# Two-layer transformer trunk with pooled mixing, windowed attention and gated FFN

A Trainium2 kernel in Tile, and a series of changes to it. Each change is traced through the code, then its result is given.

The kernel takes 1040 positions through two layers in two column chunks, the second layer giving the last 1024: a pooling mixer and a gated feed-forward, then windowed attention with sinks and a second feed-forward. Most float32 operands are split into a high and a low F32R part, and PE sums their products in PSUM. PE runs in program order under `tc.manual_schedule`; Tile orders the other engines by data dependences and gives each tile a slot of its tag. In the attention phase `q_proj` and `kv_proj` write query and key parts into `q` and `KK`. For each of 32 blocks, `scores` runs `AHEAD` = 2 blocks early, `probs_t` transposes the probabilities and `weighted` multiplies by `V`, while `fill` resumes projection generators in between.

## The inputs

The reference program's inputs, by name, type and shape:

~~~text
x: float32 [1, 1024, 1024]
meta_tokens: float32 [16, 1024]
norm_mix_pre: float32 [2, 1024]
norm_mix_post: float32 [2, 1024]
norm_ffn_pre: float32 [2, 1024]
norm_ffn_post: float32 [2, 1024]
pool_w: float32 [1, 4, 256, 256]
pool_scale: float32 [1, 1024]
kv_norm: float32 [1024]
w_k: float32 [1024, 128]
b_k: float32 [128]
w_v: float32 [1024, 128]
b_v: float32 [128]
w_q: float32 [1, 1024, 1024]
b_q: float32 [1, 1024]
w_o: float32 [1, 1024, 1024]
b_o: float32 [1, 1024]
sinks: float32 [1, 16]
rel_bias: float32 [32, 16]
w_gate_up: float32 [2, 1024, 5632]
w_down: float32 [2, 2816, 1024]
~~~

## The kernel

This version passes the check below. Parts that the changes do not touch are left out, as marked.

~~~python
import math
from contextlib import ExitStack
import concourse.bass as bass
import concourse.tile as tile
from concourse import mybir
from concourse.masks import make_identity
from concourse._compat import with_exitstack
F32 = mybir.dt.float32
F32R = mybir.dt.float32r
AF = mybir.ActivationFunctionType
ALU = mybir.AluOpType
P = 128
D = 1024
NK = D // P
L = 1040
NMETA = 16
DFF = 2816
NF = DFF // P
NH = 16
EPS = 1e-6
NEG = -1.0e30
WINDOWS = (2, 4, 8, 16)
CA = ((0, 528, 264), (528, 512, 512))
CB = ((16, 512, 512), (528, 512, 512))
C3 = float(3.0 * 2.0 ** (-2.0 / 3.0))
LNA = float(math.log(2.0) / -3.0)
(V_PRE0, V_POST0, V_FPRE0, V_FPOST0, V_KV, V_PRE1, V_POST1, V_FPRE1, V_FPOST1,
 V_SCALE, V_BO, V_BQ) = (8 * i for i in range(12))
V_BK, V_BV, V_SINK, NV = 96, 97, 98, 114
EW = 368
E_FROM, E_TO = 112, 256
BW = 240
WARM = 38
BASES = (0, 240, 480, 720, 800)
SQ_BUFS = 3
TAIL_POOL = ((0, 2, 4, 6), (0, 2, 4, 6), (1, 4))
TAIL_SUMMED = (8, 0)
TAIL_LAG = (1, 5, 0)
TAIL_AHEAD = (0, 0, 1)
SQUARE_DVE = ((0, 1),)
LO_POOL = ((1, 1), (2, 1))
MBAND_ENG = 'vggg'
TAIL = (slice(0, 256), slice(256, 512))
Q_FIRST = (12, 12)
ON_DVE = ("S2", "A22")
AHEAD = 2
FILL = (0.6, 3.8, 0.4)
FILL_S = 2.0
FILL_0 = (2.0, 4.0)
@with_exitstack
def trunk(ctx, tc, x_tok, x_ch, w_gu, w_dn, w_qkv, w_o, w_pool, vecs, bias, band, mband, out):
    nc = tc.nc
    PSUM = bass.MemoryType.PSUM
    cnt = [0]
    def name(s):
        cnt[0] += 1
        return f"{s}_{cnt[0]}"
    def pool(nm, bufs, side="left", space=None):
        kw = {} if space is None else {"space": space}
        if space is None:
            kw["side"] = side
        return tc.tile_pool(name=nm, bufs=bufs, reuse_waits="tile", **kw)
    dram = ctx.enter_context(tc.tile_pool(name="dram", bufs=1, space=bass.MemoryType.DRAM))
# ... lines 64 to 66 left out
    rawp = ctx.enter_context(pool("rawp", 2))
    tmp = ctx.enter_context(pool("tmp", 2))
    xlp = ctx.enter_context(pool("xlp", 3))
    nrp = ctx.enter_context(pool("nrp", 1))
    ctx.enter_context(tc.manual_schedule(engines={nc.tensor.engine}))
    xs, actd, held_d = {}, {}, {}
    for st in range(3):
        for c in range(2):
            xs[st, c] = dram.tile([P, NK, CA[c][1]], F32, name=f"xs{st}{c}")
    for layer, ch in enumerate((CA, CB)):
        for c in range(2):
            actd[layer, c] = dram.tile([P, NF, ch[c][1]], F32, name=f"act{layer}{c}")
        held_d[layer] = dram.tile([P, Q_FIRST[layer], 2, ch[0][1]], F32, name=f"held{layer}")
    vec = const.tile([P, NV], F32, name="vec")
    nc.sync.dma_start(vec, vecs)
    nvec = const.tile([P, NV], F32, name="nvec")
    nc.vector.tensor_scalar(nvec, vec, -1.0, None, op0=ALU.mult)
    ones = const.tile([P, P], F32, name="ones")
    nc.vector.memset(ones, 1.0 / D)
    ident = const.tile([P, P], F32, name="ident")
    make_identity(nc, ident)
    epsb = const.tile([P, 1], F32, name="epsb")
    nc.vector.memset(epsb, EPS)
    lnab = const.tile([P, 1], F32, name="lnab")
# ... lines 91 to 93 left out
    def step():
        try:
            passed.append(next(background[0]))
        except StopIteration:
            background.pop(0)
            passed.clear()
    def tick(k=1):
        for _ in range(k):
            if background:
                step()
    def drain(mark=None):
        while background and (mark is None or mark not in passed):
            step()
    def push(gen):
        background.append(gen)
        return gen
    def drain_to(gen):
        while any(g is gen for g in background):
            step()
    def lnexp_table(after):
        ld = nc.scalar.preload_act_table_set("natural_log_exp_and_others")
        if after is not None:
            tc.add_manual_dep(ld.ins, after.ins.name,
                              mybir.DependencyInfo(mybir.DependencyClass.NoSync, mybir.DependencyReason.DATA),
                              reason="table for the norm")
        return ld
    def banks_of(newbank, n, s):
        return [(newbank()[:, :s], slice(i, i + s)) for i in range(0, n, s)]
    def mm3(ps, wh, wl, xh, xl, first, last):
        for a, b, st, sp in ((wh, xh, first, False), (wh, xl, False, False), (wl, xh, False, last)):
            for t, sl in ps:
                nc.tensor.matmul(t, a, b[:, sl], start=st, stop=sp)
    def split(hi, lo, src, eng=None):
        nc.scalar.copy(hi, src)
        (eng or nc.vector).tensor_tensor(lo, src, hi.bitcast(F32), op=ALU.subtract)
    def load_w(src, gain=None, pl=None, tag="w8", eng=None):
        w = (pl or wp).tile([P, 2, 1024], F32R, tag=tag, name=name("w8"))
        raw = rawp.tile([P, 1024], F32, tag="raw", name=name("raw"))
        nc.sync.dma_start(raw, src)
        if gain is not None:
            k = gain.shape[-1]
            v = raw.rearrange("p (k n) -> p k n", k=k)
            nc.gpsimd.tensor_tensor(v, v, gain.unsqueeze(2).to_broadcast([P, k, 1024 // k]), op=ALU.mult)
        split(w[:, 0], w[:, 1], raw, eng or nc.gpsimd)
        return w
    def rstd(msrc, n, h, dst, after):
        l = tmp.tile([P, n], F32, tag="sq", name=name("l"), bufs=SQ_BUFS)
        with tc.issue_after(lnexp_table(after).ins):
            for m, sl in msrc:
                nc.scalar.activation(l[:, sl], m, AF.Ln, bias=epsb)
            nc.scalar.activation(l, l, AF.Exp, bias=lnab, scale=-0.5)
        for m, sl in msrc:
            nc.vector.scalar_tensor_tensor(out=h[:, sl], in0=m, scalar=EPS, in1=l[:, sl], op0=ALU.add, op1=ALU.mult)
        nc.vector.tensor_tensor(h, h, l, op=ALU.mult)
        nc.vector.scalar_tensor_tensor(out=dst, in0=h, scalar=-C3, in1=l, op0=ALU.add, op1=ALU.mult)
    def mean_bc(ps, src, first=True, last=True):
        for t, sl in ps:
            mi = nc.tensor.matmul(t, ones, src[:, sl], start=first, stop=last)
        return mi
    class Squares:
        def __init__(self, n, s, newbank, eng=None, summed=None):
            self.n, self.s, self.newbank, self.eng = n, s, newbank, eng
            self.summed = (NK if summed is None else summed) if eng is not None else 0
            self.acc = tmp.tile([P, n], F32, tag="acc", name=name("acc"))
            self.k, self.wait, self.ps = 0, [], None
        def add(self, src):
            if self.summed and self.k == 0:
                nc.scalar.activation(self.acc, src, AF.Square)
            else:
                q = tmp.tile([P, self.n], F32, tag="sq", name=name("sq"), bufs=SQ_BUFS)
# ... lines 164 to 171 left out
        def start(self):
            if self.ps is None:
                self.ps = banks_of(self.newbank, self.n, self.s)
                if self.summed:
                    self.mi = mean_bc(self.ps, self.acc, True, self.summed == NK)
        def pop(self):
            self.start()
            q, k = self.wait.pop(0)
            self.mi = mean_bc(self.ps, q, k == 0, k == NK - 1)
        def mean(self):
            self.start()
            while self.wait:
                self.pop()
            return self.ps, self.mi, self.acc
    def whole(hi, lo):
        return lambda m: (hi[:, m], lo[:, m])
    def halves(t0, t1):
        return lambda m: ((t0, t1)[m // 4][:, m % 4], (t0, t1)[m // 4][:, 4 + m % 4])
# ... lines 190 to 205 left out
    def follow(ins, prev):
        if prev is not None:
            tc.add_manual_dep(ins.ins, prev.ins.name,
                              mybir.DependencyInfo(mybir.DependencyClass.NoSync, mybir.DependencyReason.DATA),
                              reason="order of the blocks")
    def post_norm(sq, lag, y, cols, gpost, xsrc, xdst, pre_nr=None, nr_out=None, dst=None, gpre=None,
# ... lines 212 to 216 left out
        R = nrp.tile([P, n], F32, tag="R", name=name("R"))
# ... lines 218 to 253 left out
        for z in range(NK):
            k, i = divmod(z, 2)
            m = pairs[k][i]
            if i == 0:
                if res is None:
                    xl[k] = xlp.tile([P, 2, n], F32, tag="xl", name=name("xl"))
# ... lines 260 to 281 left out
    def combine(k, x, gpre, n, X, x0):
        n0 = x0.shape[-1]
        g1 = xlp.tile([P, 2, n0], F32, tag="xl", name=name("g1"))
        g0 = xlp.tile([P, 2, n0], F32, tag="xl", name=name("g0"))
# ... lines 286 to 292 left out
        def out(w, src):
            split(X[w][:, k], X[w][:, 4 + k], src)
# ... lines 295 to 303 left out
    def load_x(dst, src, n, gpre, hi_eng="a"):
        for m in range(NK):
            if m % 2 == 0:
                xl = xlp.tile([P, 2, n], F32, tag="xl", name=name("xl"))
                nc.sync.dma_start(xl, src[:, m:m + 2])
            split_x(dst, m, xl[:, m % 2], gpre, hi_eng)
            yield
    def newbig(n, dt=F32R):
        return big.tile([P, NK, n], dt, tag="big", name=name("big"))
    def nr_tile(store, c, n):
        def f():
            store[c] = nrp.tile([P, n], F32, tag=f"nr{c}", name=name("nr"))
            return store[c]
        return f
    def gate_up(layer, chunks, X, nr, bank, extra, before, finish):
# ... lines 319 to 321 left out
        ring = [wp.tile([P, 2, 2, 512], F32R, tag="w8", name=name("ring")) for _ in range(4)]
        slots = [t[:, i] for t in ring for i in range(2)]
        def sv(t):
            return t[:, :n0].rearrange("p (a b) -> p a b", a=ns)
        def prod(b, w, x, first):
            for k in range(4):
                for z, (i, j) in enumerate(((0, 0), (0, 1), (1, 0))):
                    for a in range(ns):
                        nc.tensor.matmul(b[:, a, :s], w[:, i, k * P:k * P + P], X[x][:, 4 * j + k, a * s:a * s + s],
                                         start=first and k == 0 and z == 0, stop=k == 3 and z == 2,
                                         skip_group_check=not first)
                if k % 2:
                    tick()
        def raw_block(q, k2):
            raw = rawp.tile([P, 1024], F32, tag="raw", name=name("raw"))
            nc.sync.dma_start(raw, w_gu[layer, q, k2])
            return raw
        def gate0(b, t):
            nc.vector.tensor_tensor(sv(t), b[:, :, :s], sv(nr[0]), op=ALU.mult)
            nc.scalar.activation(t, t, AF.Silu, scale=-1.0)
# ... lines 342 to 344 left out
        def fetch(q, k2):
            if q < NF:
                if q % 2 == 0:
                    held_raw[q, k2] = raw_block(q, k2)
                else:
                    held_raw[q, k2] = more[:, k2]
                    nc.sync.dma_start(more[:, k2], w_gu[layer, q, k2])
        def raws(q):
            Q = blocks[q]
            if Q.w is None:
                G, U = held_raw.pop((q, 0)), held_raw.pop((q, 1))
                s1, s2 = (tmp.tile([P, 512], F32, tag="sq", name=name(x), bufs=SQ_BUFS) for x in ("s1", "s2"))
                A11, A12, A21, A22 = G[:, :512], G[:, 512:], U[:, :512], U[:, 512:]
                v(s1, A21, A22, op=ALU.add)
                v(A21, A11, A21, op=ALU.subtract)
                v(s2, A22, A21, op=ALU.subtract)
                Q.w = {"A11": A11, "A12": A12, "A22": A22, "S1": s1, "S2": s2, "S3": A21}
            return Q.w
        def operand(q, what):
            src = what() if callable(what) else raws(q)["S2" if what == "S4" else what]
            w = slots[count[0] % len(slots)]
            count[0] += 1
            split(w[:, 0], w[:, 1], src, nc.vector if what in ON_DVE else nc.gpsimd)
            if what == "S2":
                v(src, raws(q)["A12"], src, op=ALU.subtract)
            if what == ("A12" if q >= nfirst else "S2"):
                fetch(q + 2, 0)
            elif what == "A22":
                fetch(q + 2, 1)
            return w
        v = nc.vector.tensor_tensor
        count = [0]
        def run(jobs):
            ready = []
            for t, (_, _, job) in enumerate(jobs):
                while len(ready) < min(len(jobs), t + len(slots) - 1):
                    q, what, _ = jobs[len(ready)]
                    ready.append(operand(q, what))
                job(ready[t])
        def first(qs):
            jobs = []
            def p1(q):
                def job(w):
                    Q = blocks[q] = Block()
                    Q.b = bank()
                    prod(Q.b, w, "B11", True)
                    Q.s1 = tmp.tile([P, n0], F32, tag="tmp", name=name("s1"))
                    nc.scalar.copy(sv(Q.s1), Q.b[:, :, :s])
                    nc.sync.dma_start(held_d[layer][:, q, 0], Q.s1)
                return job
            def p2(q):
                def job(w):
                    Q = blocks[q]
                    prod(Q.b, w, "B21", False)
                    if q == 0:
                        finish()
                    t0 = tmp.tile([P, n0], F32, tag="tmp", name=name("t0"))
                    gate0(Q.b, t0)
                    nc.sync.dma_start(held_d[layer][:, q, 1], t0)
                return job
# ... lines 405 to 410 left out
            def weights(t):
                if t % 2 == 0:
                    pair[0] = rawp.tile([P, 2, 512], F32, tag="raw", name=name("raw"))
                    for i in range(2):
                        q, half, _ = jobs[t + i]
                        nc.sync.dma_start(pair[0][:, i], w_gu[layer, q, 0, :, 512 * half:512 * half + 512])
                return pair[0][:, t % 2]
            return [(q, lambda t=t: weights(t), job) for t, (q, half, job) in enumerate(jobs)]
        def steps(q):
            Q = blocks[q] = Block()
            Q.w, full = None, q >= Q_FIRST[layer]
            def held():
                Q.st = xlp.tile([P, 2, n0], F32, tag="xl", name=name("st"))
                Q.s1, Q.t0 = Q.st[:, 0], Q.st[:, 1]
            def p6(w):
                if not full:
                    held()
                    nc.sync.dma_start(Q.st, held_d[layer][:, q])
                Q.u2 = tmp.tile([P, n0], F32, tag="acc", name=name("u2"))
                Q.u3 = tmp.tile([P, n0], F32, tag="tmp", name=name("u3"))
                Q.b2 = bank()
                prod(Q.b2, w, "T2", True)
                v(sv(Q.u2), Q.b2[:, :, :s], sv(Q.s1), op=ALU.add)
            def p1(w):
                held()
                Q.b1 = bank()
                prod(Q.b1, w, "B11", True)
                nc.scalar.copy(sv(Q.s1), Q.b1[:, :, :s])
            def p2(w):
                prod(Q.b1, w, "B21", False)
                gate0(Q.b1, Q.t0)
            def p5(w):
                Q.b3 = bank()
                prod(Q.b3, w, "T1", True)
                v(sv(Q.u3), Q.b3[:, :, :s], sv(Q.u3), op=ALU.add)
            def p7(w):
                prod(Q.b2, w, "T3", False)
                v(sv(Q.u3), Q.b2[:, :, :s], sv(Q.s1), op=ALU.add)
            def p4(w):
                prod(Q.b2, w, "T4", False)
                v(sv(Q.s1), Q.b2[:, :, :s], sv(Q.s1), op=ALU.add)
                v(Q.s1, Q.s1, Q.t0, op=ALU.mult)
                nc.sync.dma_start(ad[0][:, q], Q.s1)
            def p3(w):
                prod(Q.b3, w, "B22", False)
                v(sv(Q.u2), Q.b3[:, :, :s], sv(Q.u2), op=ALU.add)
                t1, a1 = Q.u2[:, :n1], Q.u3[:, :n1]
                nc.gpsimd.tensor_tensor(t1, t1, nr[1], op=ALU.mult)
                nc.scalar.activation(t1, t1, AF.Silu, scale=-1.0)
                v(a1, a1, t1, op=ALU.mult)
                nc.sync.dma_start(ad[1][:, q], a1)
# ... lines 462 to 472 left out
        more = wp.tile([P, 2, 1024], F32, tag="w8", name=name("more"))
# ... lines 474 to 485 left out
    def down(layer, chunks, passes, newd, wd, a2, ar, done):
        z = [0]
        def wt():
            z[0] += 1
            return (wd if z[0] % 3 == 0 else wp).tile([P, 2, 1024], F32R, tag="w8", name=name("w8"))
        for c, cols, ms, late, latek in passes:
# ... lines 492 to 494 left out
            def mm(m, k):
                if m not in held:
                    held[m] = banks_of(newd, n, s)
                a, w = kept[k]
                o = (m - ms[0]) * P
                mm3(held[m], w[:, 0, o:o + P], w[:, 1, o:o + P], a[:, 0], a[:, 1], k == 0, k == NF - 1)
            for k in range(NF):
                nw = len(ms) * P
                w = wt()
                raw = rawp.tile([P, nw], F32, tag="raw", name=name("raw"))
                nc.sync.dma_start(raw, w_dn[layer, k * P:(k + 1) * P, ms[0] * P:ms[0] * P + nw])
                split(w[:, 0, :nw], w[:, 1, :nw], raw, nc.gpsimd)
                a = a2.tile([P, 2, n], F32R, tag="a2", name=name("a2"))
                at = ar.tile([P, n], F32, tag="ar", name=name("ar"))
# ... lines 509 to 523 left out
    def newbank():
        return cur["bank"]()
    y1p = pool("y1A", 1, "right")
    y1pool = y1p.__enter__()
    with pool("y0A", 1, "right") as y0pool, pool("wdA", 2, "right") as wd, pool("actA", 2) as actp, \
            pool("ppaA", 4, space=PSUM) as ppa, pool("ppdA", 4, space=PSUM) as ppd:
        def newa():
            return ppa.tile([P, 512], F32, tag="a", name=name("a"))
        def newd():
            return ppd.tile([P, 512], F32, tag="d", name=name("d"))
# ... lines 534 to 538 left out
        E = actp.tile([P, 4, EW], F32R, tag="act", name="E")
        nb = 4 * (E_TO - E_FROM)
        first = y0pool.tile([P, nb + 2048], F32, tag="y", name="first")
# ... lines 542 to 544 left out
        E0 = xlp.tile([P, 4, BW], F32R, tag="xl", name="E0")
        nc.vector.memset(E0.bitcast(F32), 0.0)
        xta = y1pool.tile([P, 4, 1024], F32, tag="y", name="xta")
        M, xb, xt, ph, plo = [], {}, {}, {}, {}
        def token_load(i, h):
            k = 2 * i + h
            t0 = BASES[i] - NMETA + P * h
            xt[i, h] = raw = xta[:, k % 6] if k % 6 < 4 else xtb[:, k % 6 - 4]
            if t0 < 0:
                nc.vector.memset(raw[:NMETA], 0.0)
                nc.sync.dma_start(raw[NMETA:], x_tok[:P - NMETA, :])
            else:
                nc.sync.dma_start(raw, x_tok[t0:t0 + P, :])
        def token_block(i, h):
            xb[i, h] = (wd if i == 0 else wp).tile([P, 2, 1024], F32R, tag="w8", name=name("xr"))
            hi, lo = xb[i, h][:, 0], xb[i, h][:, 1]
            raw = xt[i, h]
            sc = const.tile([P, 4], F32, tag="sc", name=name("sc"), bufs=4)
# ... lines 563 to 581 left out
        def band_window(i, ticks=False):
# ... lines 583 to 585 left out
            for cb in range(NK):
# ... lines 587 to 602 left out
                if ticks:
                    tick()
        def pool_linear(c, ph, plo, y, wps, sq):
            _, n, s = CA[c]
            for m in range(NK):
# ... lines 608 to 621 left out
        for q in range(2):
            mf = xlp.tile([32, 2, 2, BW], F32, tag="xl", name=name("mf"))
            nc.sync.dma_start(mf, mband[:, 2 * q:2 * q + 2])
            for g in range(2):
                mr = tmp.tile([32, 2, BW], F32R, tag=("tmp", "acc")[q], name=name("mr"))
# ... lines 627 to 654 left out
        y0 = y0pool.tile([P, NK, 528], F32, tag="y", name="yp0")
        sq = Squares(528, 264, newa, nc.gpsimd)
        pool_linear(0, ph[0], plo[0], y0, wps, sq)
        X = {"B11": newbig(528), "B21": newbig(528)}
# ... lines 659 to 663 left out
        y1 = y1pool.tile([P, NK, 512], F32, tag="y", name="yp1")
# ... lines 665 to 668 left out
    with pool("x2A", 1, "right") as p2, pool("x1A", 1, "right") as p1, pool("x3A", 1, "right") as p3, \
            pool("pguA", 4, space=PSUM) as pgu:
        def bank_a():
            return pgu.tile([P, 2, 512], F32, tag="g", name=name("g"))
        cur["bank"] = lambda: bank_a()[:, 0]
        for t, pl in (("T2", p2), ("T1", p1), ("T3", p3)):
            X[t] = pl.tile([P, NK, 528], F32R, tag="x", name=name(t))
# ... lines 676 to 678 left out
        gate_up(0, CA, X, nr, bank_a, lambda: y1pool.tile([P, 4096], F32R, tag="y", name="extra"),
                lambda: None, lambda: drain_to(chain[0]))
    y1p.__exit__(None, None, None)
    with pool("arA", 3, "right") as ar, pool("a2A", 4, "right") as a2, pool("wdA2", 2, "right") as wd, \
            pool("pdnA", 8, space=PSUM) as pdn:
        def newd():
            return pdn.tile([P, 512], F32, tag="d", name=name("d"))
# ... lines 686 to 709 left out
        down(0, CA, ((0, slice(0, 528), range(4), 0, 1), (0, slice(0, 528), range(4, 8), 0, 1),
                     (1, slice(0, 512), range(8), 2, 3)), newd, wd, a2, ar, done_a)
        drain("x")
    wpb = []
    with pool("wdB", 2, "right") as wd, pool("wpb", 1, "right") as wpb_, pool("att", 2) as att, pool("pp_mm", 3, space=PSUM) as pp_mm, pool("pp_o", 1, space=PSUM) as pp_o, \
# ... lines 715 to 717 left out
        def bank(tag):
            return banks[tag].tile([P, 512], F32, tag=tag, name=name(tag))
        def spare(z):
            return wpb[0] if z else wp
        def newmm():
            return bank("mm")
        def newt():
            return bank("t")
        cur["bank"] = newt
        sqa[1].newbank = newmm
        background.append(post_norm(sqa[1], 2, ya_ffn[1], slice(0, 512), V_FPOST0, xs[0, 1], xs[1, 1], nr[1],
                                    nr_tile(nra, 1, 512), lag2=6))
        KK = big.tile([P, 2, 2, L], F32R, tag="big", name="KK")
        V = att.tile([P, 2, 2, 6 * P], F32R, tag="V", name="V", bufs=1)
        w_order = []
        def w_load():
            if w_order:
                src, g = w_order.pop(0)
                w_ahead.append(load_w(src, None if g is None else vec[:, g:g + NK], wd))
        def w_next():
            w = w_ahead.pop(0)
            w_load()
            return w
        def kv_evac(c, which, i, ps):
            t0, n, s = CA[c]
            sl = slice(i * s, (i + 1) * s)
            gsl = slice(t0 + i * s, t0 + (i + 1) * s)
            if which == 0:
                t = tmp.tile([P, s], F32, tag="tmp", name=name("kt"))
                nc.vector.tensor_tensor(t, ps, nra[c][:, sl], op=ALU.mult)
                nc.vector.tensor_scalar(t, t, nvec[:, V_BK:V_BK + 1], 0.125, op0=ALU.add, op1=ALU.mult)
                for kv in range(2):
                    src = t[64 * kv:64 * kv + 64]
                    own = KK[64 * kv:64 * kv + 64, kv, 0, gsl]
                    nc.scalar.copy(own, src)
                    nc.scalar.copy(KK[64 - 64 * kv:128 - 64 * kv, kv, 0, gsl], src)
                    for q in range(2):
                        nc.vector.tensor_tensor(KK[64 * q:64 * q + 64, kv, 1, gsl], src, own.bitcast(F32),
                                                op=ALU.subtract)
            else:
                if i == 0:
                    vts[c] = att.tile([P, n], F32, tag="vt", name=name("vt"), bufs=1)
                vT = vts[c]
                nc.vector.tensor_tensor(vT[:, sl], ps, nra[c][:, sl], op=ALU.mult)
                nc.scalar.activation(vT[:, sl], vT[:, sl], AF.Identity, scale=-1.0, bias=vec[:, V_BV:V_BV + 1])
        def kv_proj(c):
            t0, n, s = CA[c]
            hi, lo = xa[c]
            held = []
            for which in range(2):
                w = kvw[c, which] if c == 0 else w_next()
                for i in range(n // s):
                    sl = slice(i * s, (i + 1) * s)
                    ps = bank("s" if c == 0 and which == 0 else "mm")[:, :s]
                    for k in range(NK):
                        mm3([(ps, slice(0, s))], w[:, 0, k * P:(k + 1) * P], w[:, 1, k * P:(k + 1) * P],
                            hi[:, k, sl], lo[:, k, sl], k == 0, k == NK - 1)
                        if c == 0 and (2 * which + i, k) == (1, 1):
# ... lines 776 to 779 left out
                    while held and c in nra:
                        kv_evac(*held.pop(0))
                    yield 12 * s * 0.00042
        vts = {}
        def v_block(c, j):
            a = 0 if j == 0 else NMETA + P * (j - 1)
            rows = NMETA if j == 0 else P
            r = 64 + P * (j % 5)
            ps = bank("t")
            nc.tensor.transpose(ps[:rows, :P], vts[c][:, a - CA[c][0]:a - CA[c][0] + rows], ident)
            pv = ps[:rows, :P].rearrange("p (k d) -> p k d", k=2)
            hv = V[:rows, :, 0, r:r + 64]
            nc.scalar.copy(hv, pv)
            nc.vector.tensor_tensor(V[:rows, :, 1, r:r + 64], pv, hv.bitcast(F32), op=ALU.subtract)
        units = [(c, hg) for c in range(2) for hg in range(4)]
        nu = len(units)
        qs, os_, ya, bs, st, sqo = {}, {}, {}, {}, {}, {}
        def q_proj(u):
            c, hg = units[u]
            hi, lo = xa[c]
            o = NMETA if c == 0 else 0
            sl = slice(o, o + 512)
            q = None
            for j in range(2):
                w = w_next()
                ps = bank("mm")
                for k in range(NK):
                    mm3([(ps, slice(0, 512))], w[:, 0, k * P:(k + 1) * P], w[:, 1, k * P:(k + 1) * P], hi[:, k, sl],
                        lo[:, k, sl], k == 0, k == NK - 1)
                    if k % 2 and k < NK - 1:
                        yield 1.28
                t = tmp.tile([P, 512], F32, tag="tmp", name=name("qt"))
                nc.vector.tensor_tensor(t, ps, nra[c][:, sl], op=ALU.mult)
                if q is None:
                    qs[u] = q = spare(u in (2, 4, 6)).tile([P, 4, 512], F32R, tag="w8", name=name("qs"))
                m = 2 * hg + j
                for e in range(2):
                    hs, ls = slice(64 * e, 64 * e + 64), slice(64 - 64 * e, 128 - 64 * e)
                    nb = nvec[hs, V_BQ + m:V_BQ + m + 1]
                    nc.scalar.activation(q[hs, 2 * j + e], t[hs], AF.Identity, bias=nb)
                    nc.vector.scalar_tensor_tensor(out=q[ls, 2 * j + e], in0=t[hs], scalar=nb,
                                                   in1=q[hs, 2 * j + e].bitcast(F32), op0=ALU.add, op1=ALU.subtract)
                yield 1.28
        def o_proj(u):
            c, hg = units[u]
            if hg == 0:
                ya[c] = newbig(512, F32)
            o, y = os_[u], ya[c]
            if hg == 3:
                sqo[c] = Squares(512, 512, newmm, nc.vector)
            for half in range(2):
                w = w_next()
                for i in range(4):
                    m = 4 * half + i
                    ps = bank("mm")
                    for j in range(2):
                        ws = slice((4 * j + i) * P, (4 * j + i + 1) * P)
                        mm3([(ps, slice(0, 512))], w[:, 0, ws], w[:, 1, ws], o[:, 0, j], o[:, 1, j], j == 0, j == 1)
                    if hg == 0:
                        nc.scalar.activation(y[:, m], ps, AF.Identity, bias=vec[:, V_BO + m:V_BO + m + 1])
                    else:
                        nc.vector.tensor_tensor(y[:, m], ps, y[:, m], op=ALU.add)
                    if hg == 3:
                        sqo[c].add(y[:, m])
                    yield 1.28
            if u == 3:
                background.append(post_norm(sqo[0], 2, ya[0], slice(0, 512), V_POST1, *res[0], None,
                                            nr_tile(nr, 0, 512), lag2=20))
        def window(blk):
            u, b = divmod(blk, 4)
            c, hg = units[u]
            g = 4 * c + b
            q0 = NMETA + P * g
            w0, nw = (0, 144) if g == 0 else (q0 - P, 256)
            return u, b, c, hg, g, w0, nw
        def scores(blk):
            u, b, c, hg, g, w0, nw = window(blk)
            kv = hg // 2
            q, bt = qs[u], bs[u]
            p = att.tile([P, 4, 257], F32, tag="p", name=name("p"), bufs=AHEAD + 1)
            sm = att.tile([P, 3, 4], F32, tag="sm", name=name("sm"), bufs=4)
            nm, su, ri = (sm[:, i] for i in range(3))
            nsk = nvec[:, V_SINK + 4 * hg:V_SINK + 4 * hg + 4]
            nc.scalar.copy(p[:, :, nw], nsk)
            for j in range(2):
                ps = bank("s")
                for e in range(2):
                    hd = 2 * j + e
                    for hl in range(2):
                        nc.tensor.matmul(ps[:, 256 * e:256 * e + nw], q[:, hd, P * b:P * b + P],
                                         KK[:, kv, hl, w0:w0 + nw], start=hl == 0, stop=hl == 1)
                for e in range(2):
                    hd = 2 * j + e
                    nc.vector.tensor_tensor_reduce(out=p[:, hd, :nw], in0=ps[:, 256 * e:256 * e + nw],
                                                   in1=bt[:, hd, 256 - nw:], scale=-1.0,
                                                   scalar=nsk[:, hd:hd + 1], op0=ALU.add, op1=ALU.min,
                                                   accum_out=nm[:, hd:hd + 1])
            for hd in range(4):
                nc.scalar.activation(p[:, hd, :nw + 1], p[:, hd, :nw + 1], AF.Exp, bias=nm[:, hd:hd + 1], scale=-1.0,
                                     accum_out=su[:, hd:hd + 1])
            nc.vector.reciprocal(ri, su)
            st[blk] = [p, ri]
        def diagonal(blk):
            dg = tmp.tile([P, 4, P], F32, tag="sq", name=name("dg"), bufs=SQ_BUFS)
            for hd in range(4):
                nc.scalar.activation(dg[:, hd], ident, AF.Copy, scale=st[blk][1][:, hd:hd + 1])
            st[blk][1] = dg
        def probs_t(blk):
            u, b, c, hg, g, w0, nw = window(blk)
            p, dg = st.pop(blk)
            pT = (wpb[0] if wpb else wp).tile([P, 2, 2, 512], F32R, tag="pT" if wpb else "w8", name=name("pT"))
            for k, (r, o) in enumerate(((nw - P, 0), (P, nw - P))):
                ps = bank("t")
                for i, hd in enumerate((0, 2, 1, 3)):
                    nc.tensor.matmul(ps[:r, i * P:(i + 1) * P], p[:, hd, o:o + r], dg[:, hd], start=True, stop=True)
                split(pT[:r, 0, k], pT[:r, 1, k], ps[:r])
            st[blk] = pT
        def weighted(blk):
            u, b, c, hg, g, w0, nw = window(blk)
            kv = hg // 2
            pT = st.pop(blk)
            po = bank("o")
            i = 0
            for k in range(2):
                r = (nw - P, P)[k]
                vb = (g + k) % 5
                for e in range(2):
                    vo = 64 + P * vb if e == 0 else P * vb
                    es_ = slice(256 * e, 256 * e + 256)
                    for vh, ph_ in ((0, 0), (0, 1), (1, 0)):
                        nc.tensor.matmul(po[:, :256], V[:r, kv, vh, vo:vo + P], pT[:r, ph_, k, es_],
                                         start=i == 0, stop=i == 11)
                        i += 1
            if b == 0:
                os_[u] = spare(u == 7).tile([P, 2, 2, 512], F32R, tag="w8", name=name("oT"))
            o = os_[u]
            pv = po[:, :256].rearrange("p (j t) -> p j t", j=2)
            hv = o[:, 0, :, P * b:P * b + P]
            nc.scalar.copy(hv, pv)
            nc.vector.tensor_tensor(o[:, 1, :, P * b:P * b + P], pv, hv.bitcast(F32), op=ALU.subtract)
        res = [(xs[1, 0][:, :, NMETA:], xs[2, 0][:, :, NMETA:]), (xs[1, 1], xs[2, 1])]
        fillers = []
        credit = [0.0]
        def fill(t):
            credit[0] += t
            while credit[0] > 0 and fillers:
                try:
                    credit[0] -= next(fillers[0])
                    tick()
                except StopIteration:
                    fillers.pop(0)
            credit[0] = min(credit[0], 0.0)
        def bias_load(u):
            bs[u] = att.tile([P, 4, 256], F32, tag="bias", name=name("bias"))
            hg = units[u][1]
            nc.sync.dma_start(bs[u], bias[:, 4 * hg:4 * hg + 4, :])
        bias_load(0)
        bias_load(1)
        order = {0: ("q1", "q2"), 1: ("q3", "o0"), 2: ("k1", "q4", "o1"), 3: ("q5", "o2"), 4: ("q6", "o3"),
                 5: ("q7", "o4"), 6: ("o5",), 7: ("o6",)}
        for f in [f for u in range(nu) for f in order[u]] + ["o7"]:
            hg = units[int(f[1])][1]
            for i in range(2):
                w_order.append({"q": (w_qkv[2 * hg + i], V_PRE1), "o": (w_o[2 * hg + i], None),
                                "k": (w_qkv[8 + i], V_KV)}[f[0]])
        w_load()
        def first_v():
            for hl in range(2):
                nc.gpsimd.memset(V[:, :, hl].rearrange("p k (a b) -> p k a b", b=P)[:, :, :, 0:64].bitcast(F32), 0.0)
            for j, t in enumerate(q_proj(0)):
                if 0 < j < 6:
                    v_block(0, j - 1)
                yield t
        fillers += [kv_proj(0), first_v()]
        fill(1000)
        fillers.append(q_proj(1))
        fill(FILL_0[0])
        scores(0)
        fill(FILL_0[1])
        for b in range(1, AHEAD):
            scores(b)
            fill(FILL_S)
        diagonal(0)
        for u in range(nu):
            for b in range(4):
                blk = 4 * u + b
                if b == 0:
                    for f in order[u][u == 0:]:
                        fillers.append({"q": q_proj, "o": o_proj, "k": kv_proj}[f[0]](int(f[1])))
                if blk == 1:
                    drain()
                if blk == 7:
                    xa[1] = (newbig(512), newbig(512))
                    background.append(load_x(whole(*xa[1]), xs[1, 1], 512, None))
                if b == 0 and 0 < u < nu - 1:
                    bias_load(u + 1)
                for j in {14: (5, 6), 15: (7,), 16: (8,)}.get(blk, ()):
                    v_block(1, j)
                if blk == 28:
                    drain()
                    X = {"B11": newbig(512), "B21": newbig(512)}
                    background.append(load_x(halves(X["B11"], X["B21"]), res[0][1], 512, V_FPRE1))
                if blk + AHEAD < 4 * nu:
                    scores(blk + AHEAD)
                tick()
                fill(FILL[0])
                probs_t(blk)
                if blk + 1 < 4 * nu:
                    diagonal(blk + 1)
                tick()
                fill(FILL[1])
                weighted(blk)
                tick()
                fill(FILL[2])
        fillers.append(o_proj(nu - 1))
        fill(1000)
        drain()
    with pool("x2B", 1, "right") as p2, pool("x1B", 1, "right") as p1, pool("x3B", 1, "right") as p3, \
            pool("x4B", 1, "right") as p4, pool("pguB", 8, space=PSUM) as pgu:
        def bank_b():
            return pgu.tile([P, 1, 512], F32, tag="g", name=name("g"))
        cur["bank"] = lambda: bank_b()[:, 0]
        for t, pl in (("T2", p2), ("T1", p1), ("T3", p3), ("T4", p4)):
            X[t] = pl.tile([P, NK, 512], F32R, tag="x", name=name(t))
        X["B22"] = newbig(512)
        sqo[1].newbank = newbank
        chain[1] = push(post_norm(sqo[1], 2, ya[1], slice(0, 512), V_POST1, *res[1], None, nr_tile(nr, 1, 512),
                                  None, V_FPRE1, bank2=newbank, pace=4, comb=(X, res[0][1])))
        gate_up(1, CB, X, nr, bank_b, lambda: newbig(512).rearrange("p a b -> p (a b)"),
                lambda: None, lambda: None)
    with pool("arB", 3, "right") as ar, pool("a2B", 4, "right") as a2, pool("wdB2", 2, "right") as wd, \
            pool("pdnB", 8, space=PSUM) as pdn:
        def newd():
            return pdn.tile([P, 512], F32, tag="d", name=name("d"))
        cur["bank"] = newd
        yb, rx, sqb = {}, {}, {}
        def done_b(c, cols, ms, held):
# ... lines 1017 to 1021 left out
            parts = (cols,) if c == 0 else TAIL
            for j, part in enumerate(parts):
                i, n = c + j, part.stop - part.start
                if i not in sqb:
                    sqb[i] = Squares(n, n, newbank, nc.vector if i < 2 else nc.gpsimd, (8, 4, 4)[i])
                for m in ms:
                    (t, _), = held[m]
                    if m % 2:
                        nc.vector.tensor_copy(y[:, m, part], t[:, part])
                    else:
                        nc.scalar.copy(y[:, m, part], t[:, part])
                    sqb[i].add(y[:, m, part])
                if ms[-1] == NK - 1:
                    background.append(post_norm(sqb[i], TAIL_LAG[i], y, part, V_FPOST1, None, o, nr[c], res=rx[c],
                                                on_pool=TAIL_POOL[i], ahead=TAIL_AHEAD[i]))
            if c and ms[-1] == NK - 1:
                drain()
        down(1, CB, ((0, slice(0, 512), range(8), 0, 1), (1, slice(0, 512), range(4), 0, 1),
                     (1, slice(0, 512), range(4, 8), 0, 1)), newd, wd, a2, ar, done_b)
        drain()
def _bucket(d):
    if d < 16:
        return d
    v = math.log(d / 16.0) / math.log(8.0) * 16.0
    return min(31, 16 + int(v))
def _shape_constants():
    import numpy as np
    band = np.zeros((P, 4, E_TO - E_FROM), np.float32)
    mband = np.zeros((32, 4, 2, BW), np.float32)
    for gi, w in enumerate(WINDOWS):
        for t in range(P):
            x = P + t - NMETA - E_FROM
# ... lines 1054 to 1056 left out
        for t in range(NMETA):
            for u in range(t, t + w):
                more[NMETA + t, u] = -1.0 / min(u + 1, w)
            more[NMETA + t, t] += 1.0
        m, e = np.frexp(more)
# ... lines 1062 to 1065 left out
def kernel(**inputs):
# ... lines 1067 to 1069 left out
    I = {k: np.asarray(v) for k, v in inputs.items()}
    c = np.ascontiguousarray
    hs = np.concatenate([I["meta_tokens"], I["x"][0]], axis=0)
    band, mband = _shape_constants()
    def col(v):
        return v.reshape(-1, P).T
    vecs = np.concatenate(
        [col(I["norm_mix_pre"][0]), col(I["norm_mix_post"][0]), col(I["norm_ffn_pre"][0]), col(I["norm_ffn_post"][0]),
         col(I["kv_norm"]), col(I["norm_mix_pre"][1]), col(I["norm_mix_post"][1]), col(I["norm_ffn_pre"][1]),
         col(I["norm_ffn_post"][1]), col(I["pool_scale"][0]), col(I["b_o"][0]), col(I["b_q"][0]),
         col(I["b_k"]), col(I["b_v"]), np.tile(I["sinks"][0][None, :], (P, 1))], axis=1)
    def kblocks(w):
        n = w.shape[1] // P
        return c(w.reshape(NK, P, n, P).transpose(2, 1, 0, 3).reshape(n, P, NK * P))
# ... lines 1084 to 1090 left out
    bk = np.array([_bucket(int(v)) for v in range(P)])[np.clip(d, 0, P - 1)]
    bias = np.where(ok[:, None, :], I["rel_bias"][bk].transpose(0, 2, 1), np.float32(NEG))
    arrays = {
        "x_tok": hs, "x_ch": hs.T.reshape(NK, P, L).transpose(1, 0, 2), "w_gu": w_gu, "w_dn": I["w_down"],
# ... lines 1095 to 1099 left out
    args = [nc.dram_tensor(k, v.shape, mybir.dt.from_np(v.dtype), kind="ExternalInput").ap() for k, v in arrays.items()]
    args.append(nc.dram_tensor("out", (P, NK, 1024), F32, kind="ExternalOutput").ap())
# ... lines 1102 to 1107 left out
~~~

## The check

Each version is built for the chip and then run in the instruction-level simulator with its race detector on. The run must end, and the outputs must be finite and agree with the reference within bounds. A version can fail by a data race (a PSUM bank conflict among them), a semaphore race, a deadlock, NaN or inf, wrong values, a read of memory that it has not written, or a refusal by the build. The simulator fills memory that was never written with NaN and refuses most reads of bytes that still belong to an earlier tile. Tile gives a tile its slot at its first write; tiles of one tag take their slots in the order in which the code first writes them, while other ready work may be reordered; a deadlock over slots is found when the kernel is built.

## Change 1, to the kernel above

~~~diff
--- before.py
+++ after.py
@@ -813,12 +813,10 @@
                 if q is None:
                     qs[u] = q = spare(u in (2, 4, 6)).tile([P, 4, 512], F32R, tag="w8", name=name("qs"))
                 m = 2 * hg + j
-                for e in range(2):
-                    hs, ls = slice(64 * e, 64 * e + 64), slice(64 - 64 * e, 128 - 64 * e)
-                    nb = nvec[hs, V_BQ + m:V_BQ + m + 1]
-                    nc.scalar.activation(q[hs, 2 * j + e], t[hs], AF.Identity, bias=nb)
-                    nc.vector.scalar_tensor_tensor(out=q[ls, 2 * j + e], in0=t[hs], scalar=nb,
-                                                   in1=q[hs, 2 * j + e].bitcast(F32), op0=ALU.add, op1=ALU.subtract)
+                nb = nvec[:, V_BQ + m:V_BQ + m + 1]
+                nc.scalar.activation(q[:, j], t, AF.Identity, bias=nb)
+                nc.vector.scalar_tensor_tensor(out=q[:, 2 + j], in0=t, scalar=nb, in1=q[:, j].bitcast(F32),
+                                               op0=ALU.add, op1=ALU.subtract)
                 yield 1.28
         def o_proj(u):
             c, hg = units[u]
@@ -861,16 +859,17 @@
             nm, su, ri = (sm[:, i] for i in range(3))
             nsk = nvec[:, V_SINK + 4 * hg:V_SINK + 4 * hg + 4]
             nc.scalar.copy(p[:, :, nw], nsk)
+            se = [bank("s"), bank("s")]
             for j in range(2):
-                ps = bank("s")
+                for z, (ql, kl) in enumerate(((0, 0), (0, 1), (1, 0))):
+                    for e in range(2):
+                        hs = slice(64 * e, 64 * e + 64)
+                        nc.tensor.matmul(se[e][:, 256 * j:256 * j + nw], q[hs, 2 * ql + j, P * b:P * b + P],
+                                         KK[hs, kv, kl, w0:w0 + nw], start=z == 0, stop=z == 2)
+            for j in range(2):
                 for e in range(2):
                     hd = 2 * j + e
-                    for hl in range(2):
-                        nc.tensor.matmul(ps[:, 256 * e:256 * e + nw], q[:, hd, P * b:P * b + P],
-                                         KK[:, kv, hl, w0:w0 + nw], start=hl == 0, stop=hl == 1)
-                for e in range(2):
-                    hd = 2 * j + e
-                    nc.vector.tensor_tensor_reduce(out=p[:, hd, :nw], in0=ps[:, 256 * e:256 * e + nw],
+                    nc.vector.tensor_tensor_reduce(out=p[:, hd, :nw], in0=se[e][:, 256 * j:256 * j + nw],
                                                    in1=bt[:, hd, 256 - nw:], scale=-1.0,
                                                    scalar=nsk[:, hd:hd + 1], op0=ALU.add, op1=ALU.min,
                                                    accum_out=nm[:, hd:hd + 1])
~~~

The change stores each query pair as a full-partition high part and low part in `q`, and computes scores with 64-partition matmuls into two banks, `se[0]` and `se[1]`. Two things are to be checked: whether the `q` and `KK` slices read in `scores` match what `q_proj` and `kv_evac` write, and whether both `se` banks can be held at once with their accumulation groups kept apart.

`q_proj` holds head pair `m` in `t`, head e on rows 64e to 64e+63. `q[:, j]` takes the rounded t + nb and `q[:, 2 + j]` the remainder, so j = 0 fills planes 0 and 2, j = 1 planes 1 and 3. `scores` reads `q[hs, 2 * ql + j]`: ql = 0 is the high plane, ql = 1 the low one, `hs` the rows of head e. `kv_evac` writes both halves of `KK` planes 0 (high) and 1 (low), so `KK[hs, kv, kl]` matches. The sum is high·high, high·low, low·high, as in `mm3`.

Each `se` tile is 2 KiB, one bank. `kv_proj(0)` already lets two "s" tiles be pending: both halves take `bank("s")`, and `held` defers their evacuation until `nra[0]` exists. Head e stays in `se[e]`, at columns 256j. The Trainium skill, page "PSUM — Partial Sum Buffer", states that a starting matmul clears bits, not data, so j = 1 leaves finished j = 0 intact. The reduces that free both banks need a `p` slot last read by an earlier `probs_t`, so no wait closes a circle.

Verdict: it passes the check.

Result: the version passed the check.

## Change 2, to the kernel above

~~~diff
--- before.py
+++ after.py
@@ -46,6 +46,7 @@
 AHEAD = 2
 FILL = (0.6, 3.8, 0.4)
 FILL_S = 2.0
+NORM_ENG = 'vvvg'
 FILL_0 = (2.0, 4.0)
 @with_exitstack
 def trunk(ctx, tc, x_tok, x_ch, w_gu, w_dn, w_qkv, w_o, w_pool, vecs, bias, band, mband, out):
@@ -856,11 +857,10 @@
             u, b, c, hg, g, w0, nw = window(blk)
             kv = hg // 2
             q, bt = qs[u], bs[u]
-            p = att.tile([P, 4, 257], F32, tag="p", name=name("p"), bufs=AHEAD + 1)
-            sm = att.tile([P, 3, 4], F32, tag="sm", name=name("sm"), bufs=4)
-            nm, su, ri = (sm[:, i] for i in range(3))
-            nsk = nvec[:, V_SINK + 4 * hg:V_SINK + 4 * hg + 4]
-            nc.scalar.copy(p[:, :, nw], nsk)
+            p = att.tile([P, 4, 256], F32, tag="p", name=name("p"), bufs=AHEAD + 1)
+            sm = att.tile([P, 5, 4], F32, tag="sm", name=name("sm"), bufs=4)
+            mx, nm, su, es, ri = (sm[:, i] for i in range(5))
+            sk = vec[:, V_SINK + 4 * hg:V_SINK + 4 * hg + 4]
             for j in range(2):
                 ps = bank("s")
                 for e in range(2):
@@ -871,27 +871,33 @@
                 for e in range(2):
                     hd = 2 * j + e
                     nc.vector.tensor_tensor_reduce(out=p[:, hd, :nw], in0=ps[:, 256 * e:256 * e + nw],
-                                                   in1=bt[:, hd, 256 - nw:], scale=-1.0,
-                                                   scalar=nsk[:, hd:hd + 1], op0=ALU.add, op1=ALU.min,
-                                                   accum_out=nm[:, hd:hd + 1])
+                                                   in1=bt[:, hd, 256 - nw:], scale=1.0,
+                                                   scalar=NEG, op0=ALU.add, op1=ALU.max,
+                                                   accum_out=mx[:, hd:hd + 1])
+            nc.vector.tensor_tensor(mx, mx, sk, op=ALU.max)
+            nc.vector.tensor_scalar(nm, mx, -1.0, None, op0=ALU.mult)
+            nc.vector.tensor_tensor(es, sk, nm, op=ALU.add)
             for hd in range(4):
-                nc.scalar.activation(p[:, hd, :nw + 1], p[:, hd, :nw + 1], AF.Exp, bias=nm[:, hd:hd + 1], scale=-1.0,
+                nc.scalar.activation(p[:, hd, :nw], p[:, hd, :nw], AF.Exp, bias=nm[:, hd:hd + 1],
                                      accum_out=su[:, hd:hd + 1])
+            nc.scalar.activation(es, es, AF.Exp)
+            nc.vector.tensor_tensor(su, su, es, op=ALU.add)
             nc.vector.reciprocal(ri, su)
-            st[blk] = [p, ri]
-        def diagonal(blk):
-            dg = tmp.tile([P, 4, P], F32, tag="sq", name=name("dg"), bufs=SQ_BUFS)
             for hd in range(4):
-                nc.scalar.activation(dg[:, hd], ident, AF.Copy, scale=st[blk][1][:, hd:hd + 1])
-            st[blk][1] = dg
+                if NORM_ENG[hd] == "a":
+                    nc.scalar.activation(p[:, hd, :nw], p[:, hd, :nw], AF.Copy, scale=ri[:, hd:hd + 1])
+                else:
+                    e = nc.vector if NORM_ENG[hd] == "v" else nc.gpsimd
+                    e.tensor_scalar(p[:, hd, :nw], p[:, hd, :nw], ri[:, hd:hd + 1], None, op0=ALU.mult)
+            st[blk] = p
         def probs_t(blk):
             u, b, c, hg, g, w0, nw = window(blk)
-            p, dg = st.pop(blk)
+            p = st.pop(blk)
             pT = (wpb[0] if wpb else wp).tile([P, 2, 2, 512], F32R, tag="pT" if wpb else "w8", name=name("pT"))
             for k, (r, o) in enumerate(((nw - P, 0), (P, nw - P))):
                 ps = bank("t")
                 for i, hd in enumerate((0, 2, 1, 3)):
-                    nc.tensor.matmul(ps[:r, i * P:(i + 1) * P], p[:, hd, o:o + r], dg[:, hd], start=True, stop=True)
+                    nc.tensor.transpose(ps[:r, i * P:(i + 1) * P], p[:, hd, o:o + r], ident)
                 split(pT[:r, 0, k], pT[:r, 1, k], ps[:r])
             st[blk] = pT
         def weighted(blk):
@@ -959,7 +965,6 @@
         for b in range(1, AHEAD):
             scores(b)
             fill(FILL_S)
-        diagonal(0)
         for u in range(nu):
             for b in range(4):
                 blk = 4 * u + b
@@ -984,8 +989,6 @@
                 tick()
                 fill(FILL[0])
                 probs_t(blk)
-                if blk + 1 < 4 * nu:
-                    diagonal(blk + 1)
                 tick()
                 fill(FILL[1])
                 weighted(blk)
~~~

The change computes the softmax with a positive maximum and a separate sink term, normalises `p` in place, and replaces the `diagonal` matmuls by plain transposes. Two things are to be checked: whether the signs and the sink term through `mx`, `nm`, `es` and `su` give the same probabilities, and whether every transpose in `probs_t` reads only normalised, written columns of `p`.

`tensor_tensor_reduce` now uses `scale=1.0` and `op1=ALU.max`, so `p` holds s and `mx` its maximum, starting at `NEG`. `sk` comes from `vec`, the positive sinks; `mx` becomes max(s, sink) and `nm` its negative. `AF.Exp` with bias `nm` gives exp(s − mx) and sums it into `su`. `es` is sink − mx, is exponentiated, and is added to `su`. The denominator is therefore the sum over the window plus exp(sink − mx), the quantity that column `nw` of `p` contributed before.

The reduces write `p[:, hd, :nw]` for all four heads, and `NORM_ENG` sends heads 0 to 2 to DVE and head 3 to Pool, both on SBUF data. `probs_t` reads columns 0 to nw − P and then nw − P to nw: 16 and 128 for nw = 144, 128 and 128 for nw = 256. None passes `nw`. Four fp32 transposes fill disjoint columns of one bank; the Trainium skill, page "PSUM — Partial Sum Buffer", calls such packing fine because nothing accumulates. Both `diagonal` calls are gone, and `st[blk]` is the bare `p` that `probs_t` pops.

Verdict: it passes the check.

Result: the version passed the check.

## Change 3, on top of change 2

~~~diff
--- before.py
+++ after.py
@@ -861,16 +861,17 @@
             sm = att.tile([P, 5, 4], F32, tag="sm", name=name("sm"), bufs=4)
             mx, nm, su, es, ri = (sm[:, i] for i in range(5))
             sk = vec[:, V_SINK + 4 * hg:V_SINK + 4 * hg + 4]
+            se = [bank("s"), bank("s")]
             for j in range(2):
-                ps = bank("s")
+                for z, (ql, kl) in enumerate(((0, 0), (0, 1), (1, 0))):
+                    for e in range(2):
+                        hs = slice(64 * e, 64 * e + 64)
+                        nc.tensor.matmul(se[e][:, 256 * j:256 * j + nw], q[hs, 2 * ql + j, P * b:P * b + P],
+                                         KK[hs, kv, kl, w0:w0 + nw], start=z == 0, stop=z == 2)
+            for j in range(2):
                 for e in range(2):
                     hd = 2 * j + e
-                    for hl in range(2):
-                        nc.tensor.matmul(ps[:, 256 * e:256 * e + nw], q[:, hd, P * b:P * b + P],
-                                         KK[:, kv, hl, w0:w0 + nw], start=hl == 0, stop=hl == 1)
-                for e in range(2):
-                    hd = 2 * j + e
-                    nc.vector.tensor_tensor_reduce(out=p[:, hd, :nw], in0=ps[:, 256 * e:256 * e + nw],
+                    nc.vector.tensor_tensor_reduce(out=p[:, hd, :nw], in0=se[e][:, 256 * j:256 * j + nw],
                                                    in1=bt[:, hd, 256 - nw:], scale=1.0,
                                                    scalar=NEG, op0=ALU.add, op1=ALU.max,
                                                    accum_out=mx[:, hd:hd + 1])
~~~

The change makes `scores` hold two banks in `se` and issue three 64-partition matmuls per head, indexing `q` by `2 * ql + j`. Two things are to be checked: whether the two `se` banks can be live together without their accumulation groups disturbing each other, and whether the `q` slices read hold the high and low parts that `q_proj` writes there.

Each `bank("s")` tile is [P, 512] F32, 2 KiB, one bank, and `kv_proj(0)` already takes one such tile per half with evacuation deferred through `held`. Head e writes only `se[e]`. In it the three z steps of j = 0 end before j = 1 starts at column 256, and that start clears written bits without touching data. The groups do not disturb each other.

`q_proj` still writes `q[hs, 2 * j + e]` as the high part of head 2j + e and `q[ls, 2 * j + e]`, the other 64 rows, as its low part. `scores` reads `q[hs, 2 * ql + j]`. For head 0 (j = 0, e = 0), ql = 0 reads rows 0–63 of plane 0, its own high part, but ql = 1 reads rows 0–63 of plane 2, the high part of head 2. For head 1, ql = 0 reads rows 64–127 of plane 0, the low part of head 0. Head 2 gets the low parts of heads 1 and 3, and head 3 gets the high part of head 1 as its main term. Every slice is written and finite, so attention weights come out wrong and reach the output.

Verdict: it gives wrong values.

Result: the version gave wrong values.

~~~text
output 0 (1, 1024, 1024): relative error 4.927e-01 (under 2e-2 is asked for); farthest at (0, 689, 1011): -1.4731090068817139 for 4.623974800109863
~~~

## Change 4, on top of change 2

~~~diff
--- before.py
+++ after.py
@@ -814,12 +814,10 @@
                 if q is None:
                     qs[u] = q = spare(u in (2, 4, 6)).tile([P, 4, 512], F32R, tag="w8", name=name("qs"))
                 m = 2 * hg + j
-                for e in range(2):
-                    hs, ls = slice(64 * e, 64 * e + 64), slice(64 - 64 * e, 128 - 64 * e)
-                    nb = nvec[hs, V_BQ + m:V_BQ + m + 1]
-                    nc.scalar.activation(q[hs, 2 * j + e], t[hs], AF.Identity, bias=nb)
-                    nc.vector.scalar_tensor_tensor(out=q[ls, 2 * j + e], in0=t[hs], scalar=nb,
-                                                   in1=q[hs, 2 * j + e].bitcast(F32), op0=ALU.add, op1=ALU.subtract)
+                nb = nvec[:, V_BQ + m:V_BQ + m + 1]
+                nc.scalar.activation(q[:, j], t, AF.Identity, bias=nb)
+                nc.vector.scalar_tensor_tensor(out=q[:, 2 + j], in0=t, scalar=nb, in1=q[:, j].bitcast(F32),
+                                               op0=ALU.add, op1=ALU.subtract)
                 yield 1.28
         def o_proj(u):
             c, hg = units[u]
@@ -861,16 +859,17 @@
             sm = att.tile([P, 5, 4], F32, tag="sm", name=name("sm"), bufs=4)
             mx, nm, su, es, ri = (sm[:, i] for i in range(5))
             sk = vec[:, V_SINK + 4 * hg:V_SINK + 4 * hg + 4]
+            se = [bank("s"), bank("s")]
             for j in range(2):
-                ps = bank("s")
+                for z, (ql, kl) in enumerate(((0, 0), (0, 1), (1, 0))):
+                    for e in range(2):
+                        hs = slice(64 * e, 64 * e + 64)
+                        nc.tensor.matmul(se[e][:, 256 * j:256 * j + nw], q[hs, 2 * ql + j, P * b:P * b + P],
+                                         KK[hs, kv, kl, w0:w0 + nw], start=z == 0, stop=z == 2)
+            for j in range(2):
                 for e in range(2):
                     hd = 2 * j + e
-                    for hl in range(2):
-                        nc.tensor.matmul(ps[:, 256 * e:256 * e + nw], q[:, hd, P * b:P * b + P],
-                                         KK[:, kv, hl, w0:w0 + nw], start=hl == 0, stop=hl == 1)
-                for e in range(2):
-                    hd = 2 * j + e
-                    nc.vector.tensor_tensor_reduce(out=p[:, hd, :nw], in0=ps[:, 256 * e:256 * e + nw],
+                    nc.vector.tensor_tensor_reduce(out=p[:, hd, :nw], in0=se[e][:, 256 * j:256 * j + nw],
                                                    in1=bt[:, hd, 256 - nw:], scale=1.0,
                                                    scalar=NEG, op0=ALU.add, op1=ALU.max,
                                                    accum_out=mx[:, hd:hd + 1])
~~~

The change writes `q` as full-partition high and low planes and makes `scores` use three 64-partition matmuls per head into the two `se` banks. Two things are to be checked: whether each `q[hs, 2 * ql + j]` holds the part and head that its output columns expect, and whether the start flags in each `se` bank leave the finished columns of the other `j` intact.

`nc.scalar.activation(q[:, j], t, AF.Identity, bias=nb)` stores the high part of pair `m = 2 * hg + j` on 128 partitions, and the next instruction stores the remainder in `q[:, 2 + j]`. Rows 64e to 64e+63 belong to head 2j + e. `q[hs, 2 * ql + j]` thus reads plane 0 or 1 for ql = 0 and plane 2 or 3 for ql = 1, always on the rows of that head. `KK[hs, kv, kl]` holds the matching key part on either half, because `kv_evac` writes both halves of both planes. The result goes to `se[e]` at column 256j, where the reduce for `hd = 2 * j + e` reads it.

PE runs these 12 matmuls in program order. Between z = 0 and z = 2 of one j, the only other writes go to the other bank, so z = 1 and z = 2 find their bits set and add. The start at j = 1 clears the bits of all 2 KiB; the Trainium skill, page "PSUM — Partial Sum Buffer", states that the data stays. Columns 0 to nw are complete by then, and no later matmul of the block addresses them. `kv_proj(0)` already lets two "s" tiles be pending through `held`, so both banks can be taken at once. Both heads' sums reach the `mx` reduce whole.

Verdict: it passes the check.

Result: the version passed the check.

## Change 5, on top of change 1

~~~diff
--- before.py
+++ after.py
@@ -813,10 +813,12 @@
                 if q is None:
                     qs[u] = q = spare(u in (2, 4, 6)).tile([P, 4, 512], F32R, tag="w8", name=name("qs"))
                 m = 2 * hg + j
-                nb = nvec[:, V_BQ + m:V_BQ + m + 1]
-                nc.scalar.activation(q[:, j], t, AF.Identity, bias=nb)
-                nc.vector.scalar_tensor_tensor(out=q[:, 2 + j], in0=t, scalar=nb, in1=q[:, j].bitcast(F32),
-                                               op0=ALU.add, op1=ALU.subtract)
+                for e in range(2):
+                    hs, ls = slice(64 * e, 64 * e + 64), slice(64 - 64 * e, 128 - 64 * e)
+                    nb = nvec[hs, V_BQ + m:V_BQ + m + 1]
+                    nc.scalar.activation(q[hs, 2 * j + e], t[hs], AF.Identity, bias=nb)
+                    nc.vector.scalar_tensor_tensor(out=q[ls, 2 * j + e], in0=t[hs], scalar=nb,
+                                                   in1=q[hs, 2 * j + e].bitcast(F32), op0=ALU.add, op1=ALU.subtract)
                 yield 1.28
         def o_proj(u):
             c, hg = units[u]
~~~

The change returns `q_proj` to writing each head's high part on one partition half of `q` and its low part on the other half, leaving `scores` as it stands. Two things are to be checked: whether the slices `q[hs, 2 * ql + j]` read in `scores` agree with this layout, and whether the four planes of `q` are fully written before those reads.

`nc.scalar.activation(q[hs, 2 * j + e], t[hs], AF.Identity, bias=nb)` puts the high part of head 2j + e on its own half of plane 2j + e, and the low part goes to `q[ls, 2 * j + e]`, the opposite half. `scores` selects `q[hs, 2 * ql + j]`, which needs planes 0 and 1 high and planes 2 and 3 low on all rows. Take head 1 (j = 0, e = 1): rows 64–127 of plane 0 hold the low part of head 0, and rows 64–127 of plane 2 hold the low part of head 2. Its own high part, on rows 64–127 of plane 1, is read for head 3 instead. Head 0 adds the high part of head 2 where its low correction belongs. The layouts disagree for every head.

The loops over j and e write planes 0 to 3, each on both halves, so all 4 × 128 rows hold finite numbers, and the yields of `q_proj` keep their places. No read meets unwritten bytes. The scores mix heads, `AF.Exp` turns them into wrong weights, and `weighted` and `o_proj` carry these to the output, which disagrees with the reference.

Verdict: it gives wrong values.

Result: the version gave wrong values.

~~~text
output 0 (1, 1024, 1024): relative error 4.927e-01 (under 2e-2 is asked for); farthest at (0, 689, 1011): -1.4731091260910034 for 4.623974800109863
~~~
